# Two-layer decoder trunk with retention, mLSTM and gated feed-forward blocks

A Trainium2 kernel in Tile, and a series of changes to it. Each change is traced through the code, then its result is given.

The kernel runs two layers over 512 tokens of width 1024; each layer has a retention branch, an mLSTM branch, an output projection with a norm, and a gated feed-forward block with a second norm. Weights are packed by `_layout` as units of `[P, 1024]` in the order of `layer_plan`; each unit is loaded and split into `hi` and `lo` F32R tiles in rings of six, by `prep_to` after the first three, and `take()` hands them out strictly by count. Most activations are split the same way, and products of the parts are summed in PSUM, with four `main_bank` and four `aux_bank` slots. Attention and head norms are generators in the queue `side`, advanced one step by `slot()` between groups of main matmuls. Tile derives the semaphores and slot waits, while PE and SP keep the order in which the code is written.

## The inputs

The reference program's inputs, by name, type and shape:

~~~text
x: float32 [1, 512, 1024]
w_in: float32 [2, 1024, 8200]
b_if: float32 [2, 8]
b_merge: float32 [2, 2048]
conv_w: float32 [2, 4, 1024]
conv_b: float32 [2, 1024]
ret_norm_g: float32 [2, 1024]
mlstm_norm_g: float32 [2, 1024]
w_proj_ret: float32 [2, 1024, 1024]
w_proj_mlstm: float32 [2, 1024, 1024]
w_out: float32 [2, 1024, 1024]
ln1_g: float32 [2, 1024]
ln1_b: float32 [2, 1024]
w_gate_up: float32 [2, 1024, 5632]
w_down: float32 [2, 2816, 1024]
ln2_g: float32 [2, 1024]
ln2_b: float32 [2, 1024]
~~~

## The kernel

This version passes the check below.

~~~python
import math
from collections import deque
from contextlib import ExitStack
import concourse.bass as bass
import concourse.tile as tile
from concourse import mybir
from concourse.masks import make_identity
from concourse._compat import with_exitstack
F32 = mybir.dt.float32
F32R = mybir.dt.float32r
AF = mybir.ActivationFunctionType
ALU = mybir.AluOpType
P = 128
S = 512
DM = 1024
NB = S // P
L = 2
NH = 4
DK = 128
DV = 256
KT = DM // P
DFF = 2816
FT = DFF // P
EPS = 1e-5
ALPHA = (2 * L) ** 0.25
KSCALE = DK ** -0.5
O_RQ, O_RK, O_RV, O_RG, O_MQK, O_MV, O_MO, O_I, O_F, O_GA, O_GB = (
    0, 512, 1024, 2048, 3072, 4096, 5120, 6144, 6148, 6152, 7176)
C_BM, C_CW, C_CB, C_RG, C_MG, C_BIF, C_N = 0, 16, 48, 56, 64, 72, 73
NRING = 6
NRAW = 3
LOOK = 5
UNIT = 1024
DOWN0 = [(2 * i, 2 * i + 1) for i in range(FT // 2)]
DOWN1 = [(k, k + 1) for k in range(8, FT, 2)] + [(0, 1), (2, 3), (4, 5), (6, 7)]
def layer_plan():
    plan = []
    def feat(w, col):
        plan.append(("F", w, col))
    def tok(w, col, kts):
        for kk in kts:
            plan.append(("T", w, kk, col))
    k8 = [(2 * i, 2 * i + 1) for i in range(KT // 2)]
    for p in range(2):
        for h in (2 * p, 2 * p + 1):
            feat("in", O_RQ + h * P)
            feat("in", O_RK + h * P)
        if p == 0:
            feat("if", 0)
        tok("in", O_RV + p * 512, k8)
        tok("in", O_RG + p * 512, k8)
    for m in range(8):
        feat("in", O_GA + m * P)
    for m in range(8):
        feat("ret", m * P)
    for p in range(2):
        for h in (2 * p, 2 * p + 1):
            feat("in", O_MQK + h * P)
            feat("in", O_MQK + 512 + h * P)
        tok("in", O_MV + p * 512, k8)
        tok("in", O_MO + p * 512, k8)
    for m in range(8):
        feat("in", O_GB + m * P)
    for m in range(8):
        feat("ml", m * P)
    for c in range(2):
        tok("out", c * 512, k8)
    for j in range(FT):
        feat("gu", j * P)
        feat("gu", DFF + j * P)
    tok("down", 0, DOWN0)
    tok("down", 512, DOWN1)
    return plan
NUNIT = len(layer_plan())
@with_exitstack
def decoder_trunk(ctx: ExitStack, tc: tile.TileContext, wall, xT_in, x_in, pvec, lnp, rtab, out):
    nc = tc.nc
    ctx.enter_context(tc.manual_schedule(engines={mybir.EngineType.PE, mybir.EngineType.SP}))
    cst = ctx.enter_context(tc.tile_pool(name="cst", bufs=1))
    big = ctx.enter_context(tc.tile_pool(name="big", bufs=1))
    wp = ctx.enter_context(tc.tile_pool(name="wp", bufs=NRING))
    reg = ctx.enter_context(tc.tile_pool(name="reg", bufs=1))
    sm = ctx.enter_context(tc.tile_pool(name="sm", bufs=2))
    dr = ctx.enter_context(tc.tile_pool(name="dr", bufs=1, space=bass.MemoryType.DRAM))
    psm = ctx.enter_context(tc.tile_pool(name="psm", bufs=4, space=bass.MemoryType.PSUM))
    psa = ctx.enter_context(tc.tile_pool(name="psa", bufs=4, space=bass.MemoryType.PSUM))
    def main_bank():
        return psm.tile([P, 512], F32, tag="m", name="pm")
    def aux_bank():
        return psa.tile([P, 512], F32, tag="a", name="pa")
    def scratch(shape, name):
        return reg.tile(shape, F32, tag="sc", name=name, bufs=4)
    def bigpair(which, name):
        h = big.tile([P, KT, S], F32R, tag=f"{which}h", name=f"{name}h")
        l = big.tile([P, KT, S], F32R, tag=f"{which}l", name=f"{name}l")
        return h, l
    def lo_of(out_lo, full, hi):
        nc.vector.tensor_tensor(out=out_lo, in0=full, in1=hi.bitcast(F32), op=ALU.subtract)
    total = L * NUNIT
    raw_t, prep_t = {}, {}
    state = {"dma": 0, "prep": 0, "used": 0, "next": 0}
    def issue_dma(n):
        while state["dma"] < min(n, total):
            i = state["dma"]
            r = wp.tile([P, UNIT], F32, tag="raw", name="wraw", bufs=NRAW)
            nc.sync.dma_start(r, wall[i])
            raw_t[i] = r
            state["dma"] += 1
    def prep_to(n):
        while state["prep"] < min(n, total, state["used"] + NRING):
            i = state["prep"]
            issue_dma(i + 1)
            r = raw_t.pop(i)
            hi = wp.tile([P, UNIT], F32R, tag="hi", name="whi")
            lo = wp.tile([P, UNIT], F32R, tag="lo", name="wlo")
            nc.scalar.copy(hi, r)
            lo_of(lo, r, hi)
            prep_t[i] = (hi, lo)
            state["prep"] += 1
            issue_dma(i + NRAW)
    def take():
        i = state["next"]
        state["next"] += 1
        prep_to(i + 1)
        return prep_t.pop(i)
    def used(n=1):
        state["used"] += n
        prep_to(state["used"] + LOOK)
    side = deque()
    def slot():
        while side:
            try:
                next(side[0])
                return
            except StopIteration:
                side.popleft()
    def drain():
        while side:
            slot()
    def feat_mms(pm, w, xh, xl, c0, c1, slots=True):
        hi = w[0].rearrange("p (k m) -> p k m", k=KT)
        lo = w[1].rearrange("p (k m) -> p k m", k=KT)
        for k in range(KT):
            nc.tensor.matmul(pm[:, c0:c1], lhsT=hi[:, k], rhs=xh[:, k, c0:c1], start=(k == 0), stop=False)
            nc.tensor.matmul(pm[:, c0:c1], lhsT=hi[:, k], rhs=xl[:, k, c0:c1], start=False, stop=False)
            nc.tensor.matmul(pm[:, c0:c1], lhsT=lo[:, k], rhs=xh[:, k, c0:c1], start=False, stop=False)
            nc.tensor.matmul(pm[:, c0:c1], lhsT=lo[:, k], rhs=xl[:, k, c0:c1], start=False, stop=(k == KT - 1))
            if slots and k % 2 == 1:
                slot()
    def feat(xh, xl, evac):
        w = take()
        pm = main_bank()
        feat_mms(pm, w, xh, xl, 0, S)
        used()
        evac(pm)
    def feat_split(xh, xl, evacs, between):
        ws = [take() for _ in evacs]
        pms = [main_bank() for _ in evacs]
        for n, (pm, w) in enumerate(zip(pms, ws)):
            feat_mms(pm, w, xh, xl, 0, S // 2, False)
            between(n)
        for pm, w, ev in zip(pms, ws, evacs):
            feat_mms(pm, w, xh, xl, S // 2, S)
            used()
            ev(pm)
    def first_units(evacs):
        ws = [take() for _ in evacs[:NRAW]]
        pms = [main_bank() for _ in ws]
        for k in range(KT):
            for pm, w in zip(pms, ws):
                hi = w[0].rearrange("p (k m) -> p k m", k=KT)
                lo = w[1].rearrange("p (k m) -> p k m", k=KT)
                nc.tensor.matmul(pm, lhsT=hi[:, k], rhs=xh[:, k], start=(k == 0), stop=False)
                nc.tensor.matmul(pm, lhsT=lo[:, k], rhs=xh[:, k], start=False, stop=False)
                nc.tensor.matmul(pm, lhsT=hi[:, k], rhs=xl[:, k], start=False, stop=(k == KT - 1))
        for pm, ev in zip(pms, evacs):
            used()
            ev(pm)
        for ev in evacs[NRAW:]:
            feat(xh, xl, ev)
    def tok_mm(pm, w, j, sh, sl, k, b, first, last):
        hi = w[0].rearrange("p (k m) -> p k m", k=2)
        lo = w[1].rearrange("p (k m) -> p k m", k=2)
        a = slice(b * P, (b + 1) * P)
        nc.tensor.matmul(pm, lhsT=sh(k)[:, a], rhs=hi[:, j], start=first, stop=False)
        nc.tensor.matmul(pm, lhsT=sl(k)[:, a], rhs=hi[:, j], start=False, stop=False)
        nc.tensor.matmul(pm, lhsT=sh(k)[:, a], rhs=lo[:, j], start=False, stop=False)
        nc.tensor.matmul(pm, lhsT=sl(k)[:, a], rhs=lo[:, j], start=False, stop=last)
    def tok_units(pms, sh, sl, kts, first, last, evac=None):
        for n, kk in enumerate(kts):
            w = take()
            for b in range(NB):
                for j, k in enumerate(kk):
                    tok_mm(pms[b], w, j, sh, sl, k, b, first and n == 0 and j == 0,
                           last and n == len(kts) - 1 and j == 1)
                if last and n == len(kts) - 1 and evac:
                    evac(b, pms[b])
                if b == NB - 1:
                    used()
                slot()
    def tok_blocks(pms, sh, sl, kts, first, evac, within):
        ws = [take() for _ in kts]
        for b in range(NB):
            for n, kk in enumerate(kts):
                for j, k in enumerate(kk):
                    tok_mm(pms[b], ws[n], j, sh, sl, k, b, first and n == 0 and j == 0,
                           n == len(kts) - 1 and j == 1)
                if b == NB - 1:
                    used()
                if n == 1:
                    within(b)
            evac(b, pms[b])
    K8 = [(2 * i, 2 * i + 1) for i in range(KT // 2)]
    ident = cst.tile([P, P], F32, name="ident")
    make_identity(nc, ident)
    nhalf = cst.tile([P, NB], F32, name="nhalf")
    nc.vector.memset(nhalf, -0.5)
    pvs = []
    for l in range(L):
        pv = cst.tile([P, C_N], F32, name=f"pv{l}")
        nc.gpsimd.dma_start(pv, pvec[l])
        pvs.append(pv)
    xh, xl = bigpair("A", "x0")
    cur = "A"
    firsts = []
    for i in range(NRAW):
        firsts.append([wp.tile([P, UNIT], F32, tag="raw", name="wraw", bufs=NRAW),
                       wp.tile([P, UNIT], F32R, tag="hi", name="whi"), wp.tile([P, UNIT], F32R, tag="lo", name="wlo")])
    k0 = 0
    for n in (1, 1, 2, 2, 2):
        t = scratch([P, n, S], "xraw")
        ks, cs = slice(k0, k0 + n), slice(k0 * P, (k0 + n) * P)
        nc.sync.dma_start(t, xT_in[:, ks, :])
        for i, (r, hi, lo) in enumerate(firsts):
            nc.sync.dma_start(r[:, cs], wall[i][:, cs])
        nc.scalar.copy(xh[:, ks, :], t)
        lo_of(xl[:, ks, :], t, xh[:, ks, :])
        for r, hi, lo in firsts:
            nc.scalar.copy(hi[:, cs], r[:, cs])
            lo_of(lo[:, cs], r[:, cs], hi[:, cs])
        k0 += n
    for i, (r, hi, lo) in enumerate(firsts):
        prep_t[i] = (hi, lo)
    state["dma"] = state["prep"] = NRAW
    tab = reg.tile([P, 6, S], F32, tag="tab", name="rtab")
    nc.sync.dma_start(tab[:, 0:2], rtab[:, 0:2])
    issue_dma(NRAW + 1)
    nc.sync.dma_start(tab[:, 2:6], rtab[:, 2:6])
    issue_dma(2 * NRAW)
    x_tok = x_in
    def rstd_of(var, n):
        ve = sm.tile([P, NB], F32, tag="ve", name="ve")
        rs = sm.tile([P, NB], F32, tag="rs", name="rs")
        nc.vector.tensor_scalar(out=ve[:, :n], in0=var, scalar1=EPS, scalar2=None, op0=ALU.add)
        nc.gpsimd.tensor_tensor(out=rs[:, :n], in0=ve[:, :n], in1=nhalf[:, :n], op=ALU.pow)
        return rs
    OFF = [0, 512, 896, 1152]
    def scores(qk, hh, box, mult):
        pp = reg.tile([P, 2, 1280], F32R, tag="pp", name="pp")
        box[0] = pp
        for j in range(NB):
            n = S - j * P
            pa = aux_bank()
            nc.tensor.matmul(pa[:, :n], lhsT=qk[:, 2 * hh + 1, j * P : (j + 1) * P],
                             rhs=qk[:, 2 * hh, j * P :], start=True, stop=True)
            pf = scratch([P, 512], "pf")
            mult(pf[:, :n], pa[:, :n], j, n)
            o = OFF[j]
            nc.scalar.copy(pp[:, 0, o : o + n], pf[:, :n])
            lo_of(pp[:, 1, o : o + n], pf[:, :n], pp[:, 0, o : o + n])
            yield
    def weighted(box, vh, vl, hh, nv, done):
        pp = box[0]
        for i in range(NB):
            pa = aux_bank()
            for j in range(i + 1):
                c = OFF[j] + (i - j) * P
                ph, pl = pp[:, 0, c : c + P], pp[:, 1, c : c + P]
                nc.tensor.matmul(pa[:, :nv], lhsT=ph, rhs=vh[:, j, hh, :], start=(j == 0), stop=False)
                nc.tensor.matmul(pa[:, :nv], lhsT=ph, rhs=vl[:, j, hh, :], start=False, stop=False)
                nc.tensor.matmul(pa[:, :nv], lhsT=pl, rhs=vh[:, j, hh, :], start=False, stop=(j == i))
            done(i, pa)
            yield
    def head_norms(oo, p, gt, gain, oTh, oTl):
        rss, mvs = [], []
        for hh in range(2):
            mv = sm.tile([P, NB, 2], F32, tag="mv", name="mv")
            for b in range(NB):
                st = sm.tile([P, 6], F32, tag="st", name="st")
                nc.vector.bn_stats(st, oo[:, hh, b])
                nc.vector.bn_aggr(mv[:, b], st)
            rss.append(rstd_of(mv[:, :, 1], NB))
            mvs.append(mv)
            yield
        for hh in range(2):
            o, mv, rs = oo[:, hh], mvs[hh], rss[hh]
            for b in range(NB):
                nc.vector.scalar_tensor_tensor(out=o[:, b], in0=o[:, b], scalar=mv[:, b, 0:1],
                                               in1=gt[:, b, hh * DV : (hh + 1) * DV],
                                               op0=ALU.subtract, op1=ALU.mult)
                nc.scalar.activation(o[:, b], o[:, b], AF.Copy, scale=rs[:, b : b + 1])
                if b % 2 == 1:
                    yield
        yield
        yield
        yield
        for hh in range(2):
            for f in range(2):
                m = 2 * (2 * p + hh) + f
                pa = aux_bank()
                for b in range(NB):
                    nc.tensor.transpose(pa[:, b * P : (b + 1) * P], oo[:, hh, b, f * P : (f + 1) * P], ident)
                nc.scalar.activation(oTh[:, m], pa, AF.Copy, scale=gain[:, m : m + 1])
                nc.vector.scalar_tensor_tensor(out=oTl[:, m], in0=pa, scalar=gain[:, m : m + 1],
                                               in1=oTh[:, m].bitcast(F32), op0=ALU.mult, op1=ALU.subtract)
                yield
    def rest(n):
        for _ in range(n):
            yield
    for l in range(L):
        pv = pvs[l]
        oth = "B" if cur == "A" else "A"
        if l > 0:
            tab = reg.tile([P, 6, S], F32, tag="tab", name="rtab")
            nc.gpsimd.dma_start(tab, rtab)
        oTh, oTl = bigpair(oth, f"or{l}")
        def rot_evac(dst):
            def ev(pm):
                t = scratch([P, S], "rt")
                nc.vector.tensor_tensor(out=dst, in0=pm, in1=tab[:, 0], op=ALU.mult)
                nc.vector.tensor_tensor(out=t[0:64], in0=pm[64:128], in1=tab[0:64, 1], op=ALU.mult)
                nc.vector.tensor_tensor(out=t[64:128], in0=pm[0:64], in1=tab[64:128, 1], op=ALU.mult)
                nc.vector.tensor_tensor(out=dst, in0=dst, in1=t, op=ALU.add)
            return ev
        def split_evac(vh, vl, hh, b, src):
            nc.scalar.copy(vh, src)
            lo_of(vl, src, vh)
        rows = reg.tile([P, 4, S], F32, tag="oo", name="rows")
        cols = sm.tile([P, NB, 36], F32, tag="cols", name="cols", bufs=1)
        en = sm.tile([P, NB, NH], F32, tag="en", name="en", bufs=1)
        md = dr.tile([NH, S], F32, tag="md", name="md")
        def if_evac(pm):
            F = slice(32, 36)
            r0, r1, r2, r3 = (rows[:, i] for i in range(4))
            nc.vector.tensor_scalar(out=r0[0:36], in0=pm[0:36], scalar1=pv[0:36, C_BIF : C_BIF + 1], scalar2=None, op0=ALU.add)
            nc.scalar.activation(r1[F], r0[F], AF.Abs)
            nc.scalar.activation(r1[F], r1[F], AF.Exp, scale=-1.0)
            nc.vector.tensor_scalar(out=r2[F], in0=r1[F], scalar1=1.0, scalar2=None, op0=ALU.add)
            nc.scalar.activation(r3[F], r2[F], AF.Ln)
            nc.vector.scalar_tensor_tensor(out=r1[F], in0=r2[F], scalar=-1.0, in1=r1[F], op0=ALU.add, op1=ALU.subtract)
            nc.scalar.activation(r2[F], r3[F], AF.Exp, scale=-1.0)
            nc.vector.tensor_tensor(out=r1[F], in0=r1[F], in1=r2[F], op=ALU.mult)
            nc.vector.tensor_tensor(out=r3[F], in0=r3[F], in1=r1[F], op=ALU.subtract)
            nc.vector.scalar_tensor_tensor(out=r1[F], in0=r0[F], scalar=0.0, in1=r3[F], op0=ALU.min, op1=ALU.subtract)
            nc.vector.tensor_tensor_scan(out=r2[F], data0=r1[F], data1=r1[F], initial=0.0, op0=ALU.add, op1=ALU.min)
            nc.vector.tensor_copy(r1[0:4], r2[F])
            nc.vector.memset(r3[0:36], 0.0)
            nc.vector.tensor_tensor(out=r3[0:4], in0=r0[0:4], in1=r1[0:4], op=ALU.subtract)
            nc.vector.tensor_tensor_scan(out=r2[0:4], data0=r3[0:4], data1=r3[0:4], initial=0.0, op0=ALU.max, op1=ALU.max)
            nc.vector.scalar_tensor_tensor(out=r0[0:4], in0=r1[0:4], scalar=-1.0, in1=r2[0:4], op0=ALU.mult, op1=ALU.subtract)
            nc.vector.tensor_copy(r3[32:36], r0[0:4])
            nc.vector.tensor_scalar(out=r2[0:4], in0=r2[0:4], scalar1=-1.0, scalar2=None, op0=ALU.mult)
            nc.gpsimd.dma_start(md, r2[0:4])
        def if_cols():
            r3 = rows[:, 3]
            pa = aux_bank()
            for b in range(NB):
                nc.tensor.transpose(pa[:, b * 36 : (b + 1) * 36], r3[0:36, b * P : (b + 1) * P], ident[0:36, 0:36])
            nc.vector.tensor_copy(cols, pa[:, : NB * 36].rearrange("p (b c) -> p b c", b=NB))
            nc.scalar.activation(en, cols[:, :, 32:36], AF.Exp)
            yield
        for p in range(2):
            qk = reg.tile([P, 4, S], F32, tag="qk", name="rqk")
            rots = [rot_evac(qk[:, i]) for i in range(4)]
            if p == 0 and l > 0:
                feat_split(xh, xl, rots, between)
            elif p == 0:
                first_units(rots)
            else:
                for ev in rots:
                    feat(xh, xl, ev)
            if p == 0:
                feat(xh, xl, if_evac)
            boxes = [[None], [None]]
            def ret_mult(h):
                def mult(o, a, j, n):
                    nc.vector.tensor_tensor(out=o, in0=a, in1=tab[:, 2 + h, :n], op=ALU.mult)
                return mult
            side.append(scores(qk, 0, boxes[0], ret_mult(2 * p)))
            if p == 0:
                side.append(rest(10))
                side.append(if_cols())
            vh = reg.tile([P, NB, 2, DV], F32R, tag="vh", name="rvh")
            vl = reg.tile([P, NB, 2, DV], F32R, tag="vl", name="rvl")
            def v_evac(b, pm, vh=vh, vl=vl):
                src = pm.rearrange("p (h d) -> p h d", h=2)
                nc.scalar.copy(vh[:, b], src)
                lo_of(vl[:, b], src, vh[:, b])
            tok_units([main_bank() for _ in range(NB)], lambda k: xh[:, k], lambda k: xl[:, k], K8, True, True, v_evac)
            oo = reg.tile([P, 2, NB, DV], F32, tag="oo", name="roo")
            def o_done(hh, oo=oo):
                def done(i, pa):
                    nc.scalar.copy(oo[:, hh, i], pa[:, :DV])
                return done
            side.append(weighted(boxes[0], vh, vl, 0, DV, o_done(0)))
            side.append(scores(qk, 1, boxes[1], ret_mult(2 * p + 1)))
            side.append(rest(2))
            side.append(weighted(boxes[1], vh, vl, 1, DV, o_done(1)))
            gt = reg.tile([P, NB, 2 * DV], F32, tag="gt", name="rgt")
            def g_evac(b, pm, gt=gt):
                nc.scalar.activation(gt[:, b], pm, AF.Silu)
            tok_units([main_bank() for _ in range(NB)], lambda k: xh[:, k], lambda k: xl[:, k], K8, True, True, g_evac)
            drain()
            gain = pv[:, C_RG : C_RG + 8]
            side.append(head_norms(oo, p, gt, gain, oTh, oTl))
        sgs = [reg.tile([P, 4, S], F32, tag="qk", name="sga0"), reg.tile([P, 4, S], F32, tag="tab", name="sga1")]
        def gate_evac(m, base):
            def ev(pm):
                nc.scalar.activation(sgs[m // 4][:, m % 4], pm, AF.Sigmoid, bias=pv[:, C_BM + base + m : C_BM + base + m + 1])
            return ev
        for m in range(8):
            feat(xh, xl, gate_evac(m, 0))
        drain()
        yd = dr.tile([2, P, 4, S], F32, tag="yd", name="yd")
        def ya_evac(m):
            def ev(pm):
                s = sgs[m // 4][:, m % 4]
                nc.vector.tensor_tensor(out=s, in0=pm, in1=s, op=ALU.mult)
                if m % 4 == 3:
                    nc.gpsimd.dma_start(yd[m // 4], sgs[m // 4])
            return ev
        for m in range(8):
            feat(oTh, oTl, ya_evac(m))
        oTh, oTl = bigpair(oth, f"om{l}")
        negm = reg.tile([P, NH, S], F32, tag="tab", name="negm")
        nc.gpsimd.dma_start(negm, md.unsqueeze(0).broadcast_to([P, NH, S]))
        def conv_evac(dst, ct):
            def ev(pm):
                cw = lambda i: pv[:, C_CW + 4 * ct + i : C_CW + 4 * ct + i + 1]
                t = scratch([P, S], "cv")
                nc.scalar.activation(t, pm, AF.Identity, bias=pv[:, C_CB + ct : C_CB + ct + 1], scale=cw(3))
                for i in (2, 1, 0):
                    d = 3 - i
                    nc.vector.scalar_tensor_tensor(out=t[:, d:], in0=pm[:, : S - d], scalar=cw(i), in1=t[:, d:],
                                                   op0=ALU.mult, op1=ALU.add)
                nc.scalar.activation(dst, t, AF.Silu)
            return ev
        for p in range(2):
            qk = reg.tile([P, 4, S], F32, tag="qk", name="mqk")
            for i in range(4):
                feat(xh, xl, conv_evac(qk[:, i], (i % 2) * 4 + 2 * p + i // 2))
            boxes = [[None], [None]]
            def ml_mult(h):
                def mult(o, a, j, n):
                    nc.scalar.activation(o, negm[:, h, j * P :], AF.Exp, bias=cols[:, j, h : h + 1])
                    nc.gpsimd.affine_select(out=o[:, 0:P], in_=o[:, 0:P], pattern=[[1, P]], base=0,
                                            channel_multiplier=-1, compare_op=ALU.is_ge, fill=0.0)
                    nc.vector.scalar_tensor_tensor(out=o, in0=a, scalar=KSCALE, in1=o, op0=ALU.mult, op1=ALU.mult)
                return mult
            side.append(scores(qk, 0, boxes[0], ml_mult(2 * p)))
            vh = reg.tile([P, NB, 2, DV + 2], F32R, tag="vh", name="mvh")
            vl = reg.tile([P, NB, 2, DV + 2], F32R, tag="vl", name="mvl")
            nc.gpsimd.memset(vh[:, :, :, DV : DV + 2].bitcast(F32), 1.0)
            nc.gpsimd.memset(vl[:, :, :, DV : DV + 2].bitcast(F32), 0.0)
            def v_evac(b, pm, vh=vh, vl=vl):
                src = pm.rearrange("p (h d) -> p h d", h=2)
                nc.scalar.copy(vh[:, b, :, :DV], src)
                lo_of(vl[:, b, :, :DV], src, vh[:, b, :, :DV])
            tok_units([main_bank() for _ in range(NB)], lambda k: xh[:, k], lambda k: xl[:, k], K8, True, True, v_evac)
            oo = reg.tile([P, 2, NB, DV], F32, tag="oo", name="moo")
            def o_done(hh, h, oo=oo):
                def done(i, pa):
                    dn = sm.tile([P, 4], F32, tag="dn", name="dn")
                    nc.vector.tensor_copy(dn[:, 0:1], pa[:, DV : DV + 1])
                    nc.vector.scalar_tensor_tensor(out=dn[:, 1:2], in0=dn[:, 0:1], scalar=-1.0, in1=dn[:, 0:1],
                                                   op0=ALU.mult, op1=ALU.max)
                    nc.vector.tensor_tensor(out=dn[:, 2:3], in0=dn[:, 1:2], in1=en[:, i, h : h + 1], op=ALU.max)
                    nc.vector.reciprocal(dn[:, 3:4], dn[:, 2:3])
                    nc.scalar.activation(oo[:, hh, i], pa[:, :DV], AF.Copy, scale=dn[:, 3:4])
                return done
            side.append(weighted(boxes[0], vh, vl, 0, DV + 2, o_done(0, 2 * p)))
            side.append(scores(qk, 1, boxes[1], ml_mult(2 * p + 1)))
            side.append(rest(2))
            side.append(weighted(boxes[1], vh, vl, 1, DV + 2, o_done(1, 2 * p + 1)))
            gt = reg.tile([P, NB, 2 * DV], F32, tag="gt", name="mgt")
            def g_evac(b, pm, gt=gt):
                nc.scalar.activation(gt[:, b], pm, AF.Sigmoid)
            tok_units([main_bank() for _ in range(NB)], lambda k: xh[:, k], lambda k: xl[:, k], K8, True, True, g_evac)
            drain()
            gain = pv[:, C_MG : C_MG + 8]
            side.append(head_norms(oo, p, gt, gain, oTh, oTl))
        sgs = [reg.tile([P, 4, S], F32, tag="qk", name="sgb0"), reg.tile([P, 4, S], F32, tag="tab", name="sgb1")]
        for m in range(8):
            feat(xh, xl, gate_evac(m, 8))
        drain()
        yas = [reg.tile([P, 4, S], F32, tag="vh", name="ya0"), reg.tile([P, 4, S], F32, tag="vl", name="ya1")]
        for i in range(2):
            nc.gpsimd.dma_start(yas[i], yd[i])
        xr = []
        for b in range(NB):
            t = scratch([P, DM], "xr")
            nc.gpsimd.dma_start(t, x_tok[b * P : (b + 1) * P, :])
            xr.append(t)
        gb = reg.tile([P, 2, DM], F32, tag="pp", name="gb1")
        nc.gpsimd.dma_start(gb, lnp[l, 0:2].unsqueeze(0).broadcast_to([P, 2, DM]))
        mxh, mxl = bigpair(cur, f"mx{l}")
        def mix_evac(m):
            def ev(pm):
                s = sgs[m // 4][:, m % 4]
                nc.vector.tensor_tensor(out=s, in0=pm, in1=s, op=ALU.mult)
                nc.vector.tensor_tensor(out=s, in0=s, in1=yas[m // 4][:, m % 4], op=ALU.add)
                nc.scalar.copy(mxh[:, m], s)
                lo_of(mxl[:, m], s, mxh[:, m])
            return ev
        for m in range(8):
            feat(oTh, oTl, mix_evac(m))
        def block_norm(b, y, st, gb, dst):
            mv = sm.tile([P, 2], F32, tag="lmv", name="lmv")
            nc.vector.bn_aggr(mv, st)
            rs = rstd_of(mv[:, 1:2], 1)
            for c in range(2):
                a = slice(c * 512, (c + 1) * 512)
                nc.vector.scalar_tensor_tensor(out=y[:, a], in0=y[:, a], scalar=mv[:, 0:1], in1=gb[:, 0, a],
                                               op0=ALU.subtract, op1=ALU.mult)
            for c in range(2):
                a = slice(c * 512, (c + 1) * 512)
                nc.vector.scalar_tensor_tensor(out=y[:, a], in0=y[:, a], scalar=rs[:, 0:1], in1=gb[:, 1, a],
                                               op0=ALU.mult, op1=ALU.add)
                if dst is out:
                    nc.sync.dma_start(dst[b * P : (b + 1) * P, a], y[:, a])
            if dst is not out:
                nc.gpsimd.dma_start(dst[b * P : (b + 1) * P, :], y)
        def block_flip(b, y, nxt):
            nh, nl = nxt
            for c in range(2):
                pa = aux_bank()
                for k in range(4):
                    m = 4 * c + k
                    nc.tensor.transpose(pa[:, k * P : (k + 1) * P], y[:, m * P : (m + 1) * P], ident)
                a = (slice(None), slice(4 * c, 4 * c + 4), slice(b * P, (b + 1) * P))
                src = pa.rearrange("p (k t) -> p k t", k=4)
                nc.scalar.copy(nh[a], src)
                lo_of(nl[a], src, nh[a])
        def norm_evacs(xr, gb, dst, nxt):
            sts = [sm.tile([P, 2, 6], F32, tag=f"ls{b}", name="ls", bufs=1) for b in range(NB)]
            def half(c):
                def ev(b, pm):
                    a = slice(c * 512, (c + 1) * 512)
                    nc.vector.scalar_tensor_tensor(out=xr[b][:, a], in0=xr[b][:, a], scalar=ALPHA, in1=pm,
                                                   op0=ALU.mult, op1=ALU.add)
                    nc.vector.bn_stats(sts[b][:, c], xr[b][:, a])
                    if c == 1:
                        block_norm(b, xr[b], sts[b], gb, dst)
                return ev
            def within(b):
                if nxt is not None and b >= 2:
                    block_flip(b - 2, xr[b - 2], nxt)
            def between(n):
                if n in (0, 2):
                    block_flip(2 + n // 2, xr[2 + n // 2], nxt)
            return half(0), half(1), within, between
        x1d = dr.tile([S, DM], F32, tag="x1d", name="x1d")
        x1h, x1l = bigpair(oth, f"x1{l}")
        ev0, ev1, within, between = norm_evacs(xr, gb, x1d, (x1h, x1l))
        mh, ml = (lambda k: mxh[:, k]), (lambda k: mxl[:, k])
        tok_units([aux_bank() for _ in range(NB)], mh, ml, K8, True, True, ev0)
        tok_blocks([main_bank() for _ in range(NB)], mh, ml, K8, True, ev1, within)
        hAh, hAl = bigpair(cur, f"h{l}")
        hid = {}
        for k in range(8):
            hid[k] = (hAh[:, k], hAl[:, k])
        def piece(tag, k0):
            t = reg.tile([P, 4, S], F32R, tag=tag, name=f"hd_{tag}")
            return t
        hp = {}
        def hidden(j):
            if j in hid:
                return hid[j]
            if j < 20:
                tags = {2: ("vh", "vl"), 3: ("gt", "qk"), 4: ("pp", "oo")}[j // 4]
                if tags not in hp:
                    hp[tags] = (piece(tags[0], j), piece(tags[1], j))
                a, c = hp[tags]
                hid[j] = (a[:, j % 4], c[:, j % 4])
            else:
                if "tab" not in hp:
                    hp["tab"] = piece("tab", j)
                a = hp["tab"]
                hid[j] = (a[:, (j - 20) * 2], a[:, (j - 20) * 2 + 1])
            return hid[j]
        gates = {}
        def gate_ev(j):
            def ev(pm):
                s = scratch([P, S], "sl")
                nc.scalar.activation(s, pm, AF.Silu)
                gates[j] = s
            return ev
        def up_ev(j):
            def ev(pm):
                s = gates.pop(j)
                hh, hl = hidden(j)
                nc.vector.tensor_tensor(out=s, in0=s, in1=pm, op=ALU.mult)
                nc.scalar.copy(hh, s)
                lo_of(hl, s, hh)
            return ev
        feat_split(x1h, x1l, [gate_ev(0), up_ev(0), gate_ev(1), up_ev(1)], between)
        for j in range(2, FT):
            feat(x1h, x1l, gate_ev(j))
            feat(x1h, x1l, up_ev(j))
        xr = []
        for b in range(NB):
            t = scratch([P, DM], "xr2")
            nc.gpsimd.dma_start(t, x1d[b * P : (b + 1) * P, :])
            xr.append(t)
        hh_, hl_ = (lambda k: hid[k][0]), (lambda k: hid[k][1])
        last = l == L - 1
        if last:
            nxt, dst = None, out
        else:
            nxt = bigpair(oth, f"x2{l}")
            dst = dr.tile([S, DM], F32, tag="x2d", name="x2d")
        gb = {}
        class GB:
            def __getitem__(self, a):
                return gb[0][a]
        ev0, ev1, within, between = norm_evacs(xr, GB(), dst, nxt)
        tok_units([aux_bank() for _ in range(NB)], hh_, hl_, DOWN0, True, True, ev0)
        pms = [main_bank() for _ in range(NB)]
        tok_units(pms, hh_, hl_, DOWN1[:2], True, False)
        gb[0] = reg.tile([P, 2, DM], F32, tag="vh", name="gb2")
        nc.gpsimd.dma_start(gb[0], lnp[l, 2:4].unsqueeze(0).broadcast_to([P, 2, DM]))
        tok_units(pms, hh_, hl_, DOWN1[2:7], False, False)
        tok_blocks(pms, hh_, hl_, DOWN1[7:], False, ev1, within)
        if not last:
            xh, xl = nxt
            x_tok = dst
            cur = oth
def _layout(inputs):
    import numpy as np
    f = lambda n: np.asarray(inputs[n])
    w_in, ret, ml, wo, gu, down = (f(n) for n in ("w_in", "w_proj_ret", "w_proj_mlstm", "w_out", "w_gate_up", "w_down"))
    mats = {"in": w_in, "ret": ret, "ml": ml, "out": wo, "gu": gu, "down": down}
    plan = layer_plan()
    wall = np.zeros((L, NUNIT, P, UNIT), np.float32)
    for l in range(L):
        for i, u in enumerate(plan):
            if u[0] == "F" and u[1] == "if":
                v = wall[l, i].reshape(P, KT, P)
                for base, col in ((0, O_I), (32, O_F)):
                    v[:, :, base : base + NH] = w_in[l, :, col : col + NH].reshape(KT, P, NH).transpose(1, 0, 2)
            elif u[0] == "F":
                a = mats[u[1]][l, :, u[2] : u[2] + P]
                wall[l, i] = a.reshape(KT, P, P).transpose(1, 0, 2).reshape(P, UNIT)
            else:
                k0 = u[2][0]
                a = mats[u[1]][l, k0 * P : (k0 + 2) * P, u[3] : u[3] + 512]
                wall[l, i] = a.reshape(2, P, 512).transpose(1, 0, 2).reshape(P, UNIT)
    x = f("x")[0]
    pvec = np.zeros((L, P, C_N), np.float32)
    for l in range(L):
        pvec[l, :, C_BM : C_BM + 16] = f("b_merge")[l].reshape(16, P).T
        pvec[l, :, C_CW : C_CW + 32] = f("conv_w")[l].reshape(4, 8, P).transpose(2, 1, 0).reshape(P, 32)
        pvec[l, :, C_CB : C_CB + 8] = f("conv_b")[l].reshape(8, P).T
        pvec[l, :, C_RG : C_RG + 8] = f("ret_norm_g")[l].reshape(8, P).T
        pvec[l, :, C_MG : C_MG + 8] = f("mlstm_norm_g")[l].reshape(8, P).T
        pvec[l, 0:NH, C_BIF] = f("b_if")[l, :NH]
        pvec[l, 32 : 32 + NH, C_BIF] = f("b_if")[l, NH:]
    lnp = np.stack([f("ln1_g"), f("ln1_b"), f("ln2_g"), f("ln2_b")], axis=1)
    half = DK // 2
    inv = np.float32(10000.0) ** (-np.arange(half, dtype=np.float32) / np.float32(half))
    ang = (np.arange(S, dtype=np.float32)[None, :] * inv[:, None]).astype(np.float64)
    rtab = np.zeros((P, 6, S), np.float32)
    rtab[:half, 0] = np.cos(ang)
    rtab[half:, 0] = np.cos(ang)
    rtab[:half, 1] = -np.sin(ang)
    rtab[half:, 1] = np.sin(ang)
    rel = np.arange(S)[None, :] - np.arange(P)[:, None]
    for h in range(NH):
        g = math.log(1.0 - 2.0 ** (-5.0 - h))
        rtab[:, 2 + h] = np.where(rel >= 0, np.exp(g * np.maximum(rel, 0)) * DK ** -0.5, 0.0)
    return {
        "wall": wall.reshape(L * NUNIT, P, UNIT),
        "xt": np.ascontiguousarray(x.T.reshape(KT, P, S).transpose(1, 0, 2)),
        "xtok": np.ascontiguousarray(x),
        "pvec": pvec,
        "lnp": np.ascontiguousarray(lnp),
        "rtab": rtab,
    }
def kernel(**inputs):
    import concourse.bacc as bacc
    from concourse.bass_utils import run_bass_kernel_spmd
    arrays = _layout(inputs)
    nc = bacc.Bacc("TRN2", target_bir_lowering=False, num_devices=1)
    args = [nc.dram_tensor(k, v.shape, mybir.dt.from_np(v.dtype), kind="ExternalInput").ap() for k, v in arrays.items()]
    o = nc.dram_tensor("y", (S, DM), F32, kind="ExternalOutput").ap()
    with tile.TileContext(nc) as tc:
        decoder_trunk(tc, *args, o)
    r = run_bass_kernel_spmd(nc, [arrays], core_ids=[0])
    return r.results[0]["y"].reshape(1, S, DM)
~~~

## The check

Each version is built for the chip and then run in the instruction-level simulator with its race detector on. The run must end, and the outputs must be finite and agree with the reference within bounds. A version can fail by a data race (a PSUM bank conflict among them), a semaphore race, a deadlock, NaN or inf, wrong values, a read of memory that it has not written, or a refusal by the build. The simulator fills memory that was never written with NaN and refuses most reads of bytes that still belong to an earlier tile. Tile gives a tile its slot at its first write; tiles of one tag take their slots in the order in which the code first writes them, while other ready work may be reordered; a deadlock over slots is found when the kernel is built.

## Change 1, to the kernel above

~~~diff
--- before.py
+++ after.py
@@ -184,8 +184,7 @@
         a = slice(b * P, (b + 1) * P)
         nc.tensor.matmul(pm, lhsT=sh(k)[:, a], rhs=hi[:, j], start=first, stop=False)
         nc.tensor.matmul(pm, lhsT=sl(k)[:, a], rhs=hi[:, j], start=False, stop=False)
-        nc.tensor.matmul(pm, lhsT=sh(k)[:, a], rhs=lo[:, j], start=False, stop=False)
-        nc.tensor.matmul(pm, lhsT=sl(k)[:, a], rhs=lo[:, j], start=False, stop=last)
+        nc.tensor.matmul(pm, lhsT=sh(k)[:, a], rhs=lo[:, j], start=False, stop=last)
     def tok_units(pms, sh, sl, kts, first, last, evac=None):
         for n, kk in enumerate(kts):
             w = take()
@@ -207,7 +206,7 @@
                            n == len(kts) - 1 and j == 1)
                 if b == NB - 1:
                     used()
-                if n == 1:
+                if n == 0:
                     within(b)
             evac(b, pms[b])
     K8 = [(2 * i, 2 * i + 1) for i in range(KT // 2)]
~~~

The change drops the `sl`-by-`lo` product from `tok_mm`, moving `stop=last` to the `sh`-by-`lo` matmul, and makes `tok_blocks` call `within(b)` after its first unit, not its second. Two things are to be checked: whether three products per step keep the `tok_units` and `tok_blocks` sums within the bounds, and whether `block_flip` at its earlier place in PE order finds `xr[b - 2]` normalised and an `aux_bank` slot obtainable.

`lo_of` stores the full value minus `hi`, so each `lo` holds only what rounding to F32R left over. `tok_mm` keeps `sh`-by-`hi`, `sl`-by-`hi` and `sh`-by-`lo`; the missing term multiplies two remainders. Even if F32R kept only eight bits, each remainder would be 2^-8 of its operand and the missing term 2^-16, about 1.5e-5. The group still opens with `start=first` and closes with `stop=last` on the third matmul, so the sums hold.

`tok_blocks` always receives four units, which is 24 matmuls per block. `within` acts for `b >= 2`: PE runs blocks 0 and 1 and six matmuls of block 2 before the transposes of `xr[0]`. `evac(0, pms[0])`, with `block_norm`, is traced after block 0, so Tile orders the transposes behind its writes, and those need no later PE work.

The four `psa` slots were last read by `ev0`, traced before `tok_blocks`. The flips in blocks 2 and 3 take two banks each, and each bank is emptied by `nc.scalar.copy(nh[a], src)` and `lo_of`. Both places hold.

Verdict: it passes the check.

Result: the version passed the check.

## Change 2, to the kernel above

~~~diff
--- before.py
+++ after.py
@@ -53,6 +53,7 @@
         feat("in", O_GA + m * P)
     for m in range(8):
         feat("ret", m * P)
+    feat("if", 0)
     for p in range(2):
         for h in (2 * p, 2 * p + 1):
             feat("in", O_MQK + h * P)
@@ -143,8 +144,7 @@
         for k in range(KT):
             nc.tensor.matmul(pm[:, c0:c1], lhsT=hi[:, k], rhs=xh[:, k, c0:c1], start=(k == 0), stop=False)
             nc.tensor.matmul(pm[:, c0:c1], lhsT=hi[:, k], rhs=xl[:, k, c0:c1], start=False, stop=False)
-            nc.tensor.matmul(pm[:, c0:c1], lhsT=lo[:, k], rhs=xh[:, k, c0:c1], start=False, stop=False)
-            nc.tensor.matmul(pm[:, c0:c1], lhsT=lo[:, k], rhs=xl[:, k, c0:c1], start=False, stop=(k == KT - 1))
+            nc.tensor.matmul(pm[:, c0:c1], lhsT=lo[:, k], rhs=xh[:, k, c0:c1], start=False, stop=(k == KT - 1))
             if slots and k % 2 == 1:
                 slot()
     def feat(xh, xl, evac):
~~~

The change adds a `feat("if", 0)` entry to `layer_plan` ahead of the mLSTM units and removes the `lo`-by-`xl` matmul from `feat_mms`, moving the `stop` flag to the `lo`-by-`xh` matmul. Two things are to be checked: whether the three remaining products keep each `pm` accurate and its accumulation group closed, and whether the sequence of `take()` calls matches the order in which `_layout` packs `wall`.

`lo` and `xl` are both remainders, so the removed product is the remainder of one operand times the remainder of the other. With as few as eight bits in F32R it would be 2^-16 of a term. The group in `feat_mms` opens at `k == 0` on `hi`-by-`xh` and closes at `k == KT - 1` on `lo`-by-`xh`, 24 matmuls in all. The three products keep `pm` accurate and closed.

`_layout` packs `wall` by `enumerate(plan)`, and `take()` returns units by that index. In layer 0 the code uses 41 units through `feat(oTh, oTl, ya_evac(m))`, indices 0 to 40. Index 41 now holds the gate columns, zero except columns 0 to 3 and 32 to 35. The next take is the convolution input of query head 0, so `conv_evac` receives gate projections.

The offset persists. The first `O_MV` use of `tok_units`, index 45, receives a key unit packed as eight slices and reads it with `k=2`. Layer 1 opens with a `down` unit. The outputs are wrong.

Verdict: it gives wrong values.

Result: the version gave wrong values.

~~~text
output 0 (1, 512, 1024): relative error 1.403e+00 (under 2e-2 is asked for); farthest at (0, 502, 682): -5.0343475341796875 for 1.920798659324646
~~~

## Change 3, on top of change 1

~~~diff
--- before.py
+++ after.py
@@ -143,8 +143,7 @@
         for k in range(KT):
             nc.tensor.matmul(pm[:, c0:c1], lhsT=hi[:, k], rhs=xh[:, k, c0:c1], start=(k == 0), stop=False)
             nc.tensor.matmul(pm[:, c0:c1], lhsT=hi[:, k], rhs=xl[:, k, c0:c1], start=False, stop=False)
-            nc.tensor.matmul(pm[:, c0:c1], lhsT=lo[:, k], rhs=xh[:, k, c0:c1], start=False, stop=False)
-            nc.tensor.matmul(pm[:, c0:c1], lhsT=lo[:, k], rhs=xl[:, k, c0:c1], start=False, stop=(k == KT - 1))
+            nc.tensor.matmul(pm[:, c0:c1], lhsT=lo[:, k], rhs=xh[:, k, c0:c1], start=False, stop=(k == KT - 1))
             if slots and k % 2 == 1:
                 slot()
     def feat(xh, xl, evac):
@@ -206,7 +205,7 @@
                            n == len(kts) - 1 and j == 1)
                 if b == NB - 1:
                     used()
-                if n == 0:
+                if n == 1:
                     within(b)
             evac(b, pms[b])
     K8 = [(2 * i, 2 * i + 1) for i in range(KT // 2)]
~~~

The change removes the `lo`-by-`xl` matmul from `feat_mms`, setting `stop` on the `lo`-by-`xh` matmul instead, and returns the `within(b)` call in `tok_blocks` to the second unit. Two things are to be checked: whether three products per `k` hold every `feat` and `feat_split` result within the bounds, and whether `block_flip` inside `tok_blocks` reads `xr[b - 2]` only after `block_norm` has finished it.

`feat_mms` issues three matmuls for each of eight `k`, opening at `k == 0` and closing with `lo`-by-`xh` at `k == KT - 1`. Both `lo` and `xl` are remainders, so the absent product is second order: 2^-16 of a term even for an eight-bit F32R. `feat_split` finishes columns 0 to 255 of its four banks before columns 256 to 511 open with `start`. The Trainium skill's PSUM page states that such a start clears written-bits over the bank and leaves data alone, so the finished halves survive until `ev(pm)` reads them.

In `tok_blocks` each block has four units of six matmuls. `within(2)` now follows blocks 0 and 1 and twelve matmuls of block 2. `evac(0, pms[0])` was traced at the end of block 0, and `block_norm` there makes the last writes to `xr[0]`; the transposes in `block_flip` are traced later and read that tile, so Tile makes them wait. The same holds for `xr[1]` in block 3. `block_norm` depends on no later PE instruction, so the wait ends.

Verdict: it passes the check.

Result: the version passed the check.

## Change 4, on top of change 1

~~~diff
--- before.py
+++ after.py
@@ -53,6 +53,7 @@
         feat("in", O_GA + m * P)
     for m in range(8):
         feat("ret", m * P)
+    feat("if", 0)
     for p in range(2):
         for h in (2 * p, 2 * p + 1):
             feat("in", O_MQK + h * P)
@@ -206,7 +207,7 @@
                            n == len(kts) - 1 and j == 1)
                 if b == NB - 1:
                     used()
-                if n == 0:
+                if n == 1:
                     within(b)
             evac(b, pms[b])
     K8 = [(2 * i, 2 * i + 1) for i in range(KT // 2)]
~~~

The change adds a `feat("if", 0)` entry to `layer_plan` between the `ret` units and the mLSTM units, and moves the `within(b)` call in `tok_blocks` from the first unit to the second. Two things are to be checked: whether `block_flip` at the new position has its `xr` block and `aux_bank` slot ready, and whether the units returned by `take()` line up with the plan's order across both layers.

In `tok_blocks` a block is four units of six matmuls, so `within(2)` runs after blocks 0 and 1 and twelve matmuls of block 2. `evac(0, pms[0])`, which contains `block_norm`, is traced after block 0, so the transposes of `xr[0]` are ordered behind it. The four `aux_bank` slots were read out by `ev0` earlier, and the two flips need two banks each. This place holds.

`take()` returns `prep_t.pop(i)` for a running index. Through `ya_evac` layer 0 consumes indices 0 to 40, which match the plan. Index 41 is now the added gate unit, but the code's next use is the mLSTM query of head 0. From there each use in layer 0 receives its predecessor's unit: the first `out` step, index 81, receives the last `ml` unit.

A layer consumes 155 units of 156, so layer 1 starts at index 155, a `down` unit. Its `if_evac`, at index 159, receives the unit for `O_RK` of head 1. Past its own added entry layer 1 is two units off. No wait changes, so the run ends with wrong outputs.

Verdict: it gives wrong values.

Result: the version gave wrong values.

~~~text
output 0 (1, 512, 1024): relative error 1.403e+00 (under 2e-2 is asked for); farthest at (0, 502, 682): -5.034348964691162 for 1.920798659324646
~~~

## Change 5, to the kernel above

~~~diff
--- before.py
+++ after.py
@@ -75,7 +75,7 @@
 @with_exitstack
 def decoder_trunk(ctx: ExitStack, tc: tile.TileContext, wall, xT_in, x_in, pvec, lnp, rtab, out):
     nc = tc.nc
-    ctx.enter_context(tc.manual_schedule(engines={mybir.EngineType.PE, mybir.EngineType.SP}))
+    ctx.enter_context(tc.manual_schedule())
     cst = ctx.enter_context(tc.tile_pool(name="cst", bufs=1))
     big = ctx.enter_context(tc.tile_pool(name="big", bufs=1))
     wp = ctx.enter_context(tc.tile_pool(name="wp", bufs=NRING))
~~~

The change calls `tc.manual_schedule()` without the `engines` argument, which had named only `PE` and `SP`, so the set of engines under manual scheduling follows the call's default. Two things are to be checked: whether each engine's resulting order lets `prep_to` copies and evacuations proceed without a circular wait, and whether every first write into a reused `reg`, `wp` or PSUM slot waits only on releases that can occur before it.

In `feat`, `used()` calls `prep_to(state["used"] + LOOK)` before `evac(pm)`. With u units used, the copies traced there reach unit u + 4, whose `hi` and `lo` slots belonged to unit u − 2; its matmuls are already traced, as `state["used"] + NRING` demands. Its raw tile arrives by a DMA whose slot was freed by the copies of the unit three earlier. The evacuation behind these copies needs only work already traced. Here an engine held to the written order therefore never waits on an instruction written later.

The reused slots follow the same rule. `side` is first in, first out, so `if_cols` reads `rows` before `o_done` first writes the next `oo` tile, and the second `pp` is written after `weighted(boxes[0], ...)` has read the first. The 13 yields of `head_norms` fit in the 16 slots of the next four `feat` calls, ahead of the next `gt`. `drain()` precedes `sgs`, `yas` and `gb`, and `gb[0]` takes `vh` after `DOWN1[:2]`. Each `main_bank`, `aux_bank` or `sc` tile has its last reader written before the fourth later tile of its tag is first written; the flips read the `xr` tiles before `gate_ev(0)` or the next layer's `rot_evac` takes their slots. The written order meets every wait, whichever engines keep it.

Verdict: it passes the check.

Result: the version passed the check.
